# Stick-breaking mixer: the second half's value projection moves to banks 0 and 1 and is spread over the attention phase

A Trainium2 kernel in raw Bass, reviewed for correctness before it was run.

## The reference

~~~python
import math
import jax, jax.numpy as jnp
from jax import lax
import numpy as np
D_MODEL = 1024
BATCH = 1
SEQ = 256
DEPTH = 4
N_MIXERS = 3
BLK = 128
D_FF = 2816
PLE_DIM = 256
LN_EPS = 1e-5
ROPE_THETA = 10000.0
DEEPNORM_ALPHA = (2 * DEPTH) ** 0.25
DEEPNORM_BETA = (8 * DEPTH) ** -0.25
SB_HEADS = 16
SB_HEAD_DIM = 64
SWA_Q_HEADS = 16
SWA_KV_HEADS = 2
SWA_HEAD_DIM = 64
SWA_WINDOW = 128
DIL_HEADS = 16
DIL_HEAD_DIM = 64
DIL_GROUPS = ((128, 1), (512, 4), (2048, 16))
N_SB = (DEPTH + 2) // 3
N_SWA = (DEPTH + 1) // 3
N_DIL = DEPTH // 3
NEG_INF = -1e30
kernel_name = 'hybrid_interleaved_sb_swa_dilated_macaron'
def _layernorm(x, g, b):
    xf = x.astype(jnp.float32)
    mu = xf.mean(-1, keepdims=True)
    var = jnp.square(xf - mu).mean(-1, keepdims=True)
    y = (xf - mu) * lax.rsqrt(var + LN_EPS) * g.astype(jnp.float32) + b.astype(jnp.float32)
    return y.astype(x.dtype)
def _swiglu(x, w_in, w_out):
    gate, up = jnp.split(x @ w_in, 2, axis=-1)
    return (jax.nn.silu(gate) * up) @ w_out
def _rope_tables(seq, dh):
    pos = jnp.arange(seq, dtype=jnp.float32)
    inv = ROPE_THETA ** (-jnp.arange(0, dh, 2, dtype=jnp.float32) / dh)
    ang = pos[:, None] * inv[None, :]
    return jnp.cos(ang), jnp.sin(ang)
def _rope(x, cos, sin):
    xf = x.astype(jnp.float32)
    half = xf.shape[-1] // 2
    x1, x2 = xf[..., :half], xf[..., half:]
    c, s = cos[None, :, None, :], sin[None, :, None, :]
    return jnp.concatenate([x1 * c - x2 * s, x2 * c + x1 * s], axis=-1).astype(x.dtype)
def _banded_attention(q, k, v, max_dist, sinks):
    bsz, L, hq, dh = q.shape
    hk = k.shape[2]
    g = hq // hk
    lp = -(-L // BLK) * BLK
    pad = ((0, 0), (0, lp - L), (0, 0), (0, 0))
    nb = lp // BLK
    qb = jnp.pad(q, pad).astype(jnp.float32).reshape(bsz, nb, BLK, hk, g, dh)
    kb = jnp.pad(k, pad).astype(jnp.float32).reshape(bsz, nb, BLK, hk, dh)
    vb = jnp.pad(v, pad).astype(jnp.float32).reshape(bsz, nb, BLK, hk, dh)
    prev = ((0, 0), (1, 0), (0, 0), (0, 0), (0, 0))
    kk = jnp.concatenate([jnp.pad(kb, prev)[:, :-1], kb], axis=2)
    vv = jnp.concatenate([jnp.pad(vb, prev)[:, :-1], vb], axis=2)
    s = jnp.einsum('bnqhgd,bnkhd->bnhgqk', qb, kk) * (dh ** -0.5)
    qi = jnp.arange(BLK)[:, None]
    kj = jnp.arange(2 * BLK)[None, :]
    diff = BLK + qi - kj
    blk = jnp.arange(nb)[:, None, None]
    valid = (diff >= 0) & (diff <= max_dist) & ((blk > 0) | (kj >= BLK))
    s = jnp.where(valid[None, :, None, None], s, NEG_INF)
    m = s.max(-1)
    if sinks is not None:
        sink = sinks.astype(jnp.float32).reshape(hk, g)[None, None, :, :, None]
        m = jnp.maximum(m, sink)
        e = jnp.exp(s - m[..., None])
        den = e.sum(-1) + jnp.exp(sink - m)
    else:
        e = jnp.exp(s - m[..., None])
        den = e.sum(-1)
    lse = m + jnp.log(den)
    o = jnp.einsum('bnhgqk,bnkhd->bnqhgd', e / den[..., None], vv)
    o = o.reshape(bsz, lp, hq, dh)[:, :L]
    lse = lse.transpose(0, 1, 4, 2, 3).reshape(bsz, lp, hq)[:, :L]
    return o, lse
def _stick_breaking(q, k, v):
    bsz, S, H, dh = q.shape
    sp_len = -(-S // BLK) * BLK
    nb = sp_len // BLK
    qb = jnp.pad(q, ((0, 0), (0, sp_len - S), (0, 0), (0, 0))).astype(jnp.float32)
    qb = qb.reshape(bsz, nb, BLK, H, dh).transpose(1, 0, 3, 2, 4)
    kf = k.astype(jnp.float32)
    vf = v.astype(jnp.float32)
    kpos = jnp.arange(S)
    def block(args):
        qblk, n = args
        z = jnp.einsum('bhqd,bshd->bhqs', qblk, kf) * (dh ** -0.5)
        qpos = n * BLK + jnp.arange(BLK)
        causal = kpos[None, :] < qpos[:, None]
        sp = jnp.where(causal, jax.nn.softplus(z), 0.0)
        after = lax.cumsum(sp, axis=3, reverse=True) - sp
        a = jnp.where(causal, jnp.exp(jax.nn.log_sigmoid(z) - after), 0.0)
        return jnp.einsum('bhqs,bshd->bqhd', a, vf)
    o = lax.map(block, (qb, jnp.arange(nb)))
    return o.transpose(1, 0, 2, 3, 4).reshape(bsz, sp_len, H, dh)[:, :S].astype(q.dtype)
def _sb_mixer(x, w_in, w_out):
    bsz, S, _ = x.shape
    h = (x @ w_in).reshape(bsz, S, 3, SB_HEADS, SB_HEAD_DIM)
    o = _stick_breaking(h[:, :, 0], h[:, :, 1], h[:, :, 2])
    return o.reshape(bsz, S, SB_HEADS * SB_HEAD_DIM) @ w_out
def _swa_mixer(x, w_in, sinks, w_out, cos, sin):
    bsz, S, _ = x.shape
    nq = SWA_Q_HEADS * SWA_HEAD_DIM
    nkv = SWA_KV_HEADS * SWA_HEAD_DIM
    h = x @ w_in
    q = _rope(h[..., :nq].reshape(bsz, S, SWA_Q_HEADS, SWA_HEAD_DIM), cos, sin)
    k = _rope(h[..., nq:nq + nkv].reshape(bsz, S, SWA_KV_HEADS, SWA_HEAD_DIM), cos, sin)
    v = h[..., nq + nkv:].reshape(bsz, S, SWA_KV_HEADS, SWA_HEAD_DIM)
    o, _ = _banded_attention(q, k, v, SWA_WINDOW - 1, sinks)
    return o.reshape(bsz, S, nq).astype(x.dtype) @ w_out
def _dilated_mixer(x, w_in, w_out, cos, sin):
    bsz, S, _ = x.shape
    h = (x @ w_in).reshape(bsz, S, len(DIL_GROUPS), 3, DIL_HEADS, DIL_HEAD_DIM)
    outs, lses = [], []
    for gi, (win, dil) in enumerate(DIL_GROUPS):
        q = _rope(h[:, :, gi, 0], cos, sin)
        k = _rope(h[:, :, gi, 1], cos, sin)
        v = h[:, :, gi, 2]
        sp_len = -(-S // dil) * dil
        ls = sp_len // dil
        def strided(a):
            a = jnp.pad(a, ((0, 0), (0, sp_len - S), (0, 0), (0, 0)))
            return a.reshape(bsz, ls, dil, DIL_HEADS, DIL_HEAD_DIM).transpose(0, 2, 1, 3, 4).reshape(
                bsz * dil, ls, DIL_HEADS, DIL_HEAD_DIM)
        o, lse = _banded_attention(strided(q), strided(k), strided(v), win // dil, None)
        o = o.reshape(bsz, dil, ls, DIL_HEADS, DIL_HEAD_DIM).transpose(0, 2, 1, 3, 4).reshape(
            bsz, sp_len, DIL_HEADS, DIL_HEAD_DIM)[:, :S]
        lse = lse.reshape(bsz, dil, ls, DIL_HEADS).transpose(0, 2, 1, 3).reshape(bsz, sp_len, DIL_HEADS)[:, :S]
        outs.append(o)
        lses.append(lse)
    w = jax.nn.softmax(jnp.stack(lses), axis=0)
    o = jnp.einsum('gbsh,gbshd->bshd', w, jnp.stack(outs))
    return o.reshape(bsz, S, DIL_HEADS * DIL_HEAD_DIM).astype(x.dtype) @ w_out
def setup_inputs(seed: int = 0) -> dict:
    key = jax.random.key(seed)
    ks = jax.random.split(key, 18)
    f32 = jnp.float32
    def nrm(k, shape, scale):
        return jax.random.normal(k, shape, f32) * scale
    sb_w = SB_HEADS * SB_HEAD_DIM
    swa_in = (SWA_Q_HEADS + 2 * SWA_KV_HEADS) * SWA_HEAD_DIM
    swa_w = SWA_Q_HEADS * SWA_HEAD_DIM
    dil_in = len(DIL_GROUPS) * 3 * DIL_HEADS * DIL_HEAD_DIM
    dil_w = DIL_HEADS * DIL_HEAD_DIM
    return {
        'x': nrm(ks[0], (BATCH, SEQ, D_MODEL), 1.0),
        'p': nrm(ks[1], (DEPTH, BATCH, SEQ, PLE_DIM), 1.0),
        'ffn1_w_in': nrm(ks[2], (DEPTH, D_MODEL, 2 * D_FF), D_MODEL ** -0.5),
        'ffn1_w_out': nrm(ks[3], (DEPTH, D_FF, D_MODEL), D_FF ** -0.5 * DEEPNORM_BETA),
        'ffn2_w_in': nrm(ks[4], (DEPTH, D_MODEL, 2 * D_FF), D_MODEL ** -0.5),
        'ffn2_w_out': nrm(ks[5], (DEPTH, D_FF, D_MODEL), D_FF ** -0.5 * DEEPNORM_BETA),
        'ln_g': 1.0 + nrm(ks[6], (DEPTH, 3, D_MODEL), 0.02),
        'ln_b': nrm(ks[7], (DEPTH, 3, D_MODEL), 0.02),
        'sb_w_in': nrm(ks[8], (N_SB, D_MODEL, 3 * sb_w), D_MODEL ** -0.5),
        'sb_w_out': nrm(ks[9], (N_SB, sb_w, D_MODEL), sb_w ** -0.5 * DEEPNORM_BETA),
        'swa_w_in': nrm(ks[10], (N_SWA, D_MODEL, swa_in), D_MODEL ** -0.5),
        'swa_sinks': nrm(ks[11], (N_SWA, SWA_Q_HEADS), 0.5),
        'swa_w_out': nrm(ks[12], (N_SWA, swa_w, D_MODEL), swa_w ** -0.5 * DEEPNORM_BETA),
        'dil_w_in': nrm(ks[13], (N_DIL, D_MODEL, dil_in), D_MODEL ** -0.5),
        'dil_w_out': nrm(ks[14], (N_DIL, dil_w, D_MODEL), dil_w ** -0.5 * DEEPNORM_BETA),
        'ple_w_proj': nrm(ks[15], (DEPTH, PLE_DIM, D_MODEL), PLE_DIM ** -0.5),
        'ple_w_gate': nrm(ks[16], (DEPTH, D_MODEL, D_MODEL), D_MODEL ** -0.5),
    }
def reference(x, p, ffn1_w_in, ffn1_w_out, ffn2_w_in, ffn2_w_out, ln_g, ln_b,
              sb_w_in, sb_w_out, swa_w_in, swa_sinks, swa_w_out, dil_w_in, dil_w_out,
              ple_w_proj, ple_w_gate):
    S = x.shape[1]
    cos, sin = _rope_tables(S, SWA_HEAD_DIM)
    a = DEEPNORM_ALPHA
    for i in range(DEPTH):
        kind, j = i % N_MIXERS, i // N_MIXERS
        x = _layernorm(a * x + 0.5 * _swiglu(x, ffn1_w_in[i], ffn1_w_out[i]), ln_g[i, 0], ln_b[i, 0])
        if kind == 0:
            mix = _sb_mixer(x, sb_w_in[j], sb_w_out[j])
        elif kind == 1:
            mix = _swa_mixer(x, swa_w_in[j], swa_sinks[j], swa_w_out[j], cos, sin)
        else:
            mix = _dilated_mixer(x, dil_w_in[j], dil_w_out[j], cos, sin)
        x = _layernorm(a * x + mix, ln_g[i, 1], ln_b[i, 1])
        x = _layernorm(a * x + 0.5 * _swiglu(x, ffn2_w_in[i], ffn2_w_out[i]), ln_g[i, 2], ln_b[i, 2])
        x = x + jax.nn.sigmoid(x @ ple_w_gate[i]) * (p[i] @ ple_w_proj[i])
    return x
_drawn_inputs = setup_inputs
def setup_inputs(seed=0):
    import zlib
    import numpy as np
    out = dict(_drawn_inputs(seed))
    spreads = {}
    factors = {'swa_sinks': 24.833}
    for name, (base, spread) in spreads.items():
        noise = np.random.default_rng([zlib.crc32(name.encode()), seed]).standard_normal(out[name].shape)
        drawn = base * np.exp(spread * noise) if base else spread * noise
        out[name] = __import__('jax').numpy.asarray(drawn.astype(out[name].dtype))
    for name, factor in factors.items():
        out[name] = (out[name] * factor).astype(out[name].dtype)
    return out
~~~

## The kernel before

This version passed the check below.

Parts that the change does not touch are left out, as marked.

~~~python
from contextlib import ExitStack
import concourse.bass as bass
from concourse import mybir
F32 = mybir.dt.float32
F32R = mybir.dt.float32r
I32 = mybir.dt.int32
ALU = mybir.AluOpType
ACT = mybir.ActivationFunctionType
P = 128
D = 1024
S = 256
NT = S // P
DEPTH = 4
FF = 2816
PLE = 256
HD = 64
HALF = 8
PAIRS = HALF // 2
ALPHA = (2 * DEPTH) ** 0.25
EPS = 1e-5
NEG = -1e30
RING = 6
LEAD = 4
UW = 1024
BLK = 512
NJ = FF // BLK
DIL = ((128, 1), (512, 4), (2048, 16))
NG = len(DIL)
CONST = {}
# ... lines 30 to 34 left out
    _at += _n
CONST_W = _at
def mixer_of(l):
    return ("sb", "swa", "dil")[l % 3]
class Signal:
    def __init__(self, sem):
        self.sem, self.place = sem, {}
    def note(self, *key):
        self.place[key] = len(self.place) + 1
    def at(self, *key):
        return self.place[key]
def steps_of(l):
    kind = mixer_of(l)
    if kind == "swa":
        return [("q", 0, 0), ("kv", 0, 0), ("q", 1, 0), ("attn", 0, 0), ("attn", 1, 0)]
    steps = []
    for hh in range(2):
        for g in range(NG if kind == "dil" else 1):
            steps += [("q", hh, g), ("k", hh, g), ("v", hh, g)]
        steps.append(("attn", hh, 0))
    return steps
def bank_of(kind, what, hh):
    if kind == "swa":
        return {"q": (0, 2)[hh], "kv": 6}[what]
    return {"q": 0, "k": 2, "v": 6}[what]
def units_of(step):
    return 2 if step == "kv" else 4
def build_program(nc, A, out):
    ctx = ExitStack()
    with ctx:
        def sb(name, shape, dt=F32):
            return ctx.enter_context(nc.sbuf_tensor(name, shape, dt))
        raw = sb("raw", [P, RING, UW])
        wh = sb("wh", [P, RING, UW], F32R)
        wl = sb("wl", [P, RING, UW], F32R)
        x = sb("x", [P, NT, D])
        xh = sb("xh", [P, D // P, NT, P], F32R)
        xl = sb("xl", [P, D // P, NT, P], F32R)
        hth = sb("hth", [P, 6, NT, P], F32R)
        htl = sb("htl", [P, 6, NT, P], F32R)
        pth = sb("pth", [P, 2, NT, P], F32R)
        ptl = sb("ptl", [P, 2, NT, P], F32R)
        pin = sb("pin", [P, NT, PLE])
        gb = sb("gb", [P, 2, D])
        consts = sb("consts", [P, CONST_W])
        ident_r = sb("ident_r", [P, P], F32R)
        kill_r = sb("kill_r", [P, 2, P], F32R)
        rsum = sb("rsum", [P, NT, 2])
        nmean = sb("nmean", [P, NT, 1])
# ... lines 84 to 115 left out
        ps = ctx.enter_context(nc.psum_tensor("ps", [P, 8, BLK], F32))
# ... lines 117 to 128 left out
        def signal(name):
            return Signal(ctx.enter_context(nc.semaphore(name)))
        def semaphore(name):
            return ctx.enter_context(nc.semaphore(name))
        landed = [semaphore(f"landed{s}") for s in range(RING)]
        hi_done = semaphore("hi_done")
        lo_done = semaphore("lo_done")
        w_used = semaphore("w_used")
        x_landed = [semaphore(f"x_landed{t}") for t in range(NT)]
        i_landed = semaphore("i_landed")
        c_landed = semaphore("c_landed")
        g_landed = semaphore("g_landed")
        b_landed = semaphore("b_landed")
        p_landed = semaphore("p_landed")
        stored = [semaphore(f"stored{t}") for t in range(NT)]
        acc_ready = signal("acc_ready")
        t_ready = signal("t_ready")
        th_done = signal("th_done")
        tl_done = signal("tl_done")
        silu_done = signal("silu_done")
# ... lines 149 to 154 left out
        tok_done = signal("tok_done")
        v_done = signal("v_done")
        s_done = signal("s_done")
        e_done = signal("e_done")
# ... lines 159 to 166 left out
        own_act = semaphore("own_act")
        own_dve = semaphore("own_dve")
        mh_done = semaphore("mh_done")
        masks_done = semaphore("masks_done")
# ... lines 171 to 177 left out
        UNITS = u
        NST = len(stages)
        ends = {}
        def note_stream(key, i):
            for t in range(NT):
                for c in range(2):
                    t_ready.note(key, i, t, c), th_done.note(key, i, t, c), tl_done.note(key, i, t, c)
        note_stream("x", 0)
        for kind, l, i, u0, n in stages:
            if kind in ("ffn1", "ffn2"):
                for j in range(NJ + 1):
# ... lines 189 to 191 left out
                    silu_done.note(i, j), h_done.note(i, j)
                    t_ready.note("h", i, j), th_done.note("h", i, j), tl_done.note("h", i, j)
            elif kind == "mix":
                at = u0
                for what, hh, g in steps_of(l):
                    if what != "attn":
                        at += units_of(what)
                        ends[what, i, hh, g] = at
                        if what != "v":
                            tok_done.note(what, i, hh, g)
                            th_done.note(what, i, hh, g)
                            if (mixer_of(l), hh) != ("swa", 1):
                                t_ready.note(what, i, hh, g)
                        if what in ("v", "kv"):
                            v_done.note(i, hh, g)
                    elif mixer_of(l) == "sb":
                        for h in range(PAIRS):
# ... lines 209 to 244 left out
        def _(sp):
            st = {"u": 0}
            def load(src, rows, cols, ncol, base=None):
                u = st["u"]
                st["u"] += 1
                if u >= RING:
                    sp.wait_ge(lo_done, u - RING + 1 + (0 if base is None else base))
                nk = UW // ncol
                v = src.rearrange("(k p) n -> p k n", p=P)
# ... lines 254 to 292 left out
            for kind, l, i, u0, n in stages:
# ... lines 294 to 298 left out
                elif kind == "mix":
# ... lines 300 to 311 left out
                    y = [(k, c) for k in range(0, 8, 2) for c in range(2)]
                    for k, c in y[0:4] + sorted(y[4:8], key=lambda kc: kc[1]):
                        load(wout, k, c * BLK, BLK)
                else:
# ... lines 316 to 346 left out
        def _(act):
            st = {"u": 0, "own": 0}
            def own(ins):
                st["own"] += 1
                ins.then_inc(own_act, 1)
                act.wait_ge(own_act, st["own"])
            def split(n=1, loop=None):
                for _ in range(n):
                    u = st["u"]
# ... lines 356 to 363 left out
            def stream_t(key, i, t):
                for c in range(2):
                    wait(act, t_ready, key, i, t, c)
                    act.activation(xh[:, 4 * c:4 * c + 4, t, :], ps[:, 2 * t + c, :].rearrange("p (k m) -> p k m", m=P),
                                   ACT.Copy).then_inc(th_done.sem, 1)
            def hidden_t(i, j, n, at, dj=0):
                act.wait_ge(t_ready.sem, t_ready.at("h", i, j) + dj)
                for t in range(NT):
                    ins = act.activation(hth[:, at:at + n, t, :], ps[:, 2 + t, 0:n * P].rearrange("p (c m) -> p c m", m=P), ACT.Copy)
                ins.then_inc(th_done.sem, 1)
            def silu(i, j, n, dj=0):
                act.wait_ge(w_used, ends["gate", i, j] + 12 * dj)
# ... lines 376 to 395 left out
            def boundary(kind, i):
# ... lines 397 to 401 left out
                for t in range(NT):
# ... lines 403 to 405 left out
                    if i + 1 < NST:
                        if t == 0 and kind != "ple":
                            split(2)
                        stream_t("x", i + 1, t)
            def copy_t(kind, i, what, hh, g):
                wait(act, t_ready, what, i, hh, g)
                n = 2 if what == "kv" else 4
                dst = kT[:, g] if what != "q" else qT[:, hh if kind == "swa" else g]
                for t in range(NT):
                    ins = act.activation(dst[:, 0:n, t * P:(t + 1) * P],
                                         ps[:, 4 + t, 0:n * P].rearrange("p (c m) -> p c m", m=P), ACT.Copy)
                ins.then_inc(th_done.sem, 1)
            def softmax_half(kind, i, hh):
                ng = NG if kind == "dil" else 1
# ... lines 420 to 429 left out
                def evacuate(h):
                    for t in range(NT):
                        wait(act, t_ready, "e", i, hh, h, t)
                        bank, w = (1, 6)[t], of_tile(t, ng)
                        act.activation(eT.rearrange("p m q -> p (m q)")[:, w],
                                       ps[:, bank:bank + 2, :].rearrange("p b n -> p (b n)")[:, 0:w.stop - w.start],
                                       ACT.Copy).then_inc(eT_done.sem, 1)
                exps(0)
                for h in range(HALF):
                    if h + 1 < HALF:
                        exps(h + 1)
                    evacuate(h)
            def stick_half(i, hh):
                def logs(h):
                    wait(act, acc_ready, "z", i, hh, h)
                    if h >= 2:
                        wait(act, sp_done, i, hh, h - 2)
                    w = sw[:, h % 2]
                    own(act.activation(w, zpair(h), ACT.Abs))
                    own(act.activation(w, w, ACT.Exp, scale=-1.0))
                    act.activation(w, w, ACT.Ln, bias=1.0).then_inc(ln_done.sem, 1)
                def weights(h):
                    wait(act, cum_done, i, hh, h)
                    act.activation(sa[:, h % 2], zpair(h), ACT.Exp).then_inc(a_done.sem, 1)
                fill_split = split if hh == 0 else lambda: None
                for h in range(0, PAIRS, 2):
                    logs(h)
                    if h:
                        fill_split()
                    logs(h + 1)
                    fill_split()
                    weights(h)
                    if not h:
                        fill_split()
                    weights(h + 1)
            def mix(l, i):
                kind = mixer_of(l)
                u_out = ends["y", i] - 8
                late = []
                for what, hh, g in steps_of(l):
                    if what == "attn":
                        for step in late:
                            copy_t(kind, i, *step)
                        late = []
                        if hh == 1:
                            act.wait_ge(w_used, u_out)
                            wait(act, o_done, i)
                            act.activation(xh[:, 0:4], o, ACT.Copy).then_inc(th_done.sem, 1)
                        stick_half(i, hh) if kind == "sb" else softmax_half(kind, i, hh)
                        if (kind, hh) == ("swa", 0):
                            copy_t(kind, i, "q", 1, 0)
                        wait(act, acc_ready, "o", i, hh)
                        if hh == 0:
                            act.activation(o, oall, ACT.Copy).then_inc(o_done.sem, 1)
                        else:
                            act.activation(xh[:, 4:8], oall, ACT.Copy).then_inc(th_done.sem, 1)
                        continue
                    nu = units_of(what)
                    if kind == "sb" and (what, hh) == ("q", 1):
                        late = [(what, hh, g)]
                        continue
                    if kind == "swa":
                        split(nu)
                        if (what, hh) != ("q", 1):
                            late += [(what, hh, g)]
                        continue
                    split(nu - 1)
                    for step in late:
                        copy_t(kind, i, *step)
                    split(1)
                    late = [(what, hh, g)] if what != "v" else []
                split(4)
            def ple(i):
                split(2)
                wait(act, t_ready, "p", i)
                act.activation(pth[:], ps[:, 0, :].rearrange("p (c t m) -> p c t m", c=2, t=NT), ACT.Copy).then_inc(th_done.sem, 1)
                split(4)
                wait(act, acc_ready, "gate", i)
                sigmoid(i, 0)
            def sigmoid(i, t):
                act.activation(eg[:, t, :], ps[:, 4 + 2 * t:6 + 2 * t, :].rearrange("p c n -> p (c n)"),
                               ACT.Sigmoid).then_inc(sig_done.sem, 1)
            split(1)
            stream_t("x", 0, 0)
            split(3)
# ... lines 515 to 537 left out
        def _(dve):
# ... lines 539 to 555 left out
            def stream_t(key, i, t):
                for c in range(2):
                    wait(dve, th_done, key, i, t, c)
                    dve.tensor_tensor(xl[:, 4 * c:4 * c + 4, t, :], ps[:, 2 * t + c, :].rearrange("p (k m) -> p k m", m=P),
                                      xh[:, 4 * c:4 * c + 4, t, :].bitcast(F32), ALU.subtract).then_inc(tl_done.sem, 1)
            def hidden_t(i, j, n, at, dj=0):
                dve.wait_ge(th_done.sem, th_done.at("h", i, j) + dj)
                for t in range(NT):
                    ins = dve.tensor_tensor(htl[:, at:at + n, t, :], ps[:, 2 + t, 0:n * P].rearrange("p (c m) -> p c m", m=P),
# ... lines 565 to 640 left out
            def rotate(dst, bank, n, cs, t):
# ... lines 642 to 653 left out
                return ins
            def tokens(kind, what, i, hh, g):
                dve.wait_ge(w_used, ends[what, i, hh, g])
                pair = bank_of(kind, what, hh)
                if what in ("q", "k", "kv"):
                    for t in range(NT):
                        if kind == "sb":
                            if what == "q":
                                ins = dve.tensor_scalar(qk[:, t, :], ps[:, pair + t, :], HD ** -0.5, None, ALU.mult)
                            else:
                                ins = dve.tensor_copy(qk[:, t, :], ps[:, pair + t, :])
# ... lines 665 to 674 left out
                if what == "v":
                    ins = dve.tensor_copy(vv[:, g, :, :], ps[:, pair:pair + 2, :])
                    ins.then_inc(v_done.sem, 1)
                if what == "kv":
                    ins = dve.tensor_copy(vv[:, 0, :, 0:P], ps[:, pair:pair + 2, P:2 * P])
                    ins.then_inc(v_done.sem, 1)
            def softmax_half(kind, i, hh):
                ng = NG if kind == "dil" else 1
# ... lines 683 to 689 left out
                        z = ps[:, bank:bank + 2, :].rearrange("p b n -> p (b n)")[:, 0:w.stop - w.start]
                        low = nsink[:, hh * HALF + h:hh * HALF + h + 1] if kind == "swa" else -NEG
                        dve.tensor_tensor_reduce(sc[:, h % 3, w], z, const(kind)[:, w], -1.0, low, ALU.add, ALU.min,
                                                 nmx[:, 0, 2 * h + t:2 * h + t + 1]).then_inc(s_done.sem, 1)
                def normalize(h):
                    both = slice(2 * h, 2 * h + 2)
                    wait(dve, e_done, i, hh, h, 1)
                    if kind == "swa":
                        own(dve.tensor_tensor(nmx[:, 1, both], nmx[:, 1, both], nmx[:, 2, both], ALU.add))
                    own(dve.reciprocal(nmx[:, 3, both], nmx[:, 1, both]))
                    for t in range(NT):
                        w = of_tile(t, ng)
                        dve.tensor_scalar(sc[:, h % 3, w], sc[:, h % 3, w], nmx[:, 3, 2 * h + t:2 * h + t + 1], None,
                                          ALU.mult).then_inc(p_done.sem, 1)
                scores(0)
                scores(1)
                for h in range(HALF):
                    normalize(h)
                    if h + 2 < HALF:
                        scores(h + 2)
            def stick_half(i, hh):
                def soft(h):
                    wait(dve, ln_done, i, hh, h)
                    dve.scalar_tensor_tensor(ssp[:, h % 2], zpair(h), 0.0, sw[:, h % 2], ALU.max, ALU.add).then_inc(sp_done.sem, 1)
                fill_split = split if hh == 0 else lambda: None
                for h in range(0, PAIRS, 2):
                    soft(h)
                    if h:
                        fill_split()
                    soft(h + 1)
                    fill_split()
                    if not h:
                        fill_split()
            def mix(l, i):
                kind = mixer_of(l)
                for what, hh, g in steps_of(l):
                    if what == "attn":
                        if hh == 1:
                            wait(dve, th_done, "o", i, 0)
                            dve.tensor_tensor(xl[:, 0:4], o, xh[:, 0:4].bitcast(F32), ALU.subtract).then_inc(tl_done.sem, 1)
                        stick_half(i, hh) if kind == "sb" else softmax_half(kind, i, hh)
                        if hh == 1:
                            wait(dve, th_done, "o", i, 1)
                            dve.tensor_tensor(xl[:, 4:8], oall, xh[:, 4:8].bitcast(F32), ALU.subtract).then_inc(tl_done.sem, 1)
                        continue
                    if not (kind == "sb" and (what, hh) == ("q", 1)):
                        split(units_of(what))
                    tokens(kind, what, i, hh, g)
                split(4)
            def ple(i):
                split(2)
                wait(dve, th_done, "p", i)
                dve.tensor_tensor(ptl[:], ps[:, 0, :].rearrange("p (c t m) -> p c t m", c=2, t=NT), pth[:].bitcast(F32),
                                  ALU.subtract).then_inc(tl_done.sem, 1)
                split(4)
            split(1)
            stream_t("x", 0, 0)
            split(3)
            stream_t("x", 0, 1)
            for kind, l, i, u0, n in stages:
                assert st["u"] == u0 + LEAD, (kind, st["u"], u0)
                if i == 1:
                    dve.wait_ge(c_landed, 16)
                    dve.wait_ge(p_landed, 16)
                    own(dve.tensor_scalar(nsink[:], const("sink"), -1.0, None, ALU.mult))
                if kind in ("ffn1", "ffn2"):
                    ffn(i)
                elif kind == "mix":
                    mix(l, i)
# ... lines 759 to 763 left out
        def _(pe):
            st = {"u": 0}
            def three(out_, a_h, a_l, u, k, ncol, start, stop, cols=None):
                b_h = view(wh, u % RING, ncol)[:, k, :]
                b_l = view(wl, u % RING, ncol)[:, k, :]
# ... lines 769 to 771 left out
            def unit(u, t, bank, chunk0, ncol, ah, al, start, stop):
                nk = UW // ncol
                for k in range(nk):
                    ins = three(ps[:, bank, 0:ncol], ah[:, chunk0 + k, t, :], al[:, chunk0 + k, t, :], u, k, ncol,
                                start and k == 0, stop and k == nk - 1)
                return ins
            def ready(u, du=0):
                pe.wait_ge(lo_done, u + 1 + du)
            def run(items, by_tile, du=0, y=(), before=None):
                u = st["u"]
                st["u"] += len(items)
# ... lines 783 to 806 left out
            def stream_t(key, i, t):
                for c in range(2):
# ... lines 809 to 812 left out
                    transposes(x[:, t, :], 4, 2 * t + c, t, c * BLK).then_inc(t_ready.sem, 1)
            def y_items(nunits, ah, al, banks=lambda t, c: 4 + 2 * t + c, n0=0, chunk0=0, first=True, last=True):
                items = []
                for n in range(nunits):
                    k, c = n // 2, n % 2
                    items.append(lambda t, k=k, c=c: (banks(t, c), chunk0 + 2 * k, BLK, ah, al, first and k == 0,
                                                      last and k == nunits // 2 - 1))
                return items
            def col_items(pair, ncol, ah=xh, al=xl):
                nk = UW // ncol
                n = 8 // nk
                return [lambda t, m=m: (pair + t, m * nk, ncol, ah, al, m == 0, m == n - 1) for m in range(n)]
            def hidden_t(i, j, n, dj=0):
                pe.wait_ge(h_done.sem, h_done.at(i, j) + dj)
# ... lines 827 to 829 left out
            def opening(i, half1):
# ... lines 831 to 837 left out
                return f
            def closing(i, more=None):
                def f(t, n):
                    if more:
                        more(t, n)
                    if (t, n) == (1, 3) and i + 1 < NST:
                        stream_t("x", i + 1, 0)
                return f
            def ffn(i):
                run(col_items(0, BLK), True, before=opening(i, 2))
                run(col_items(2, BLK), False)
                def block_of(j, dj, first):
                    du = 12 * dj
                    g = col_items(0, BLK)
                    pe.wait_ge(silu_done.sem, silu_done.at(i, j - 1) + dj)
                    run(g[0:3], False, du=du)
                    hidden_t(i, j - 1, 4, dj)
                    run(g[3:4], False, du=du)
                    pe.wait_ge(tl_done.sem, tl_done.at("h", i, j - 1) + dj)
                    run(y_items(4, hth, htl, first=first, last=False), False, du=du)
                    run(col_items(2, BLK), False, du=du)
                block_of(1, 0, True)
                with pe.Fori(0, NJ - 2) as r:
                    block_of(2, r, False)
                st["u"] += 12 * (NJ - 3)
                g = col_items(0, 256)
                wait(pe, silu_done, i, NJ - 1)
                run(g[0:1], False)
                hidden_t(i, NJ - 1, 4)
                run(g[1:2], False)
                wait(pe, tl_done, "h", i, NJ - 1)
                run(col_items(2, 256), False)
                down = y_items(4, hth, htl, first=False, last=False)
                run(down[0:1], False)
                hidden_t(i, NJ, 2)
                run(down[1:2], False)
                last = y_items(2, hth, htl, chunk0=4, first=False)
                run([down[2], last[0], down[3], last[1]], True, y=(1, 3),
                    before=closing(i, lambda t, n: wait(pe, tl_done, "h", i, NJ) if (t, n) == (0, 1) else None))
            def attn_z(i, hh, h, t, ng, kc):
                pb = HD * (h % 2)
                for g in range(ng):
                    bank = 0 if t == 0 else 4 + (g * 256) // BLK
                    at = (g * (t + 1) * P) % BLK
                    ins = pe.matmul(ps[:, bank, at:at + (t + 1) * P],
                                    qT[pb:pb + HD, g if kc is None else hh, h // 2, t * P:(t + 1) * P],
                                    kT[pb:pb + HD, g, h // 2 if kc is None else kc, 0:(t + 1) * P], start=True, stop=True)
                ins.then_inc(acc_ready.sem, 1)
            def softmax_half(kind, i, hh, v_key):
                ng = NG if kind == "dil" else 1
                kc = None if kind == "dil" else hh
                def z(h):
                    for t in range(NT):
# ... lines 891 to 893 left out
                def tr(h):
# ... lines 895 to 897 left out
                    if (kind, hh, h) == ("swa", 0, HALF - 1):
                        head_t(kind, i, "q", 1, 0)
                def av(h):
                    for t in range(NT):
# ... lines 902 to 912 left out
                z(1)
                wait(pe, v_done, *v_key)
                if kind == "swa":
                    wait(pe, tok_done, "q", i, 1, 0)
# ... lines 917 to 925 left out
            def stick_half(i, hh, filler, v_key):
                def z(h):
                    for m in range(2):
                        pb = HD * m
                        q, k = qT[pb:pb + HD, 0, h, :], kT[pb:pb + HD, 0, h, :]
                        pe.matmul(zpair(h)[:, m, 0:S], k[:, 0:P], q, start=True, stop=False)
                        pe.matmul(zpair(h)[:, m, S:S + P], k[:, P:S], q[:, P:S], start=False, stop=False)
                        ins = pe.matmul(zpair(h)[:, m, :].rearrange("p (b q) -> p b q", q=P)[:, 0:3:2, :], ident_r[:], kill_r[:],
                                        start=False, stop=True)
                    ins.then_inc(acc_ready.sem, 1)
                def cum(h):
                    wait(pe, sp_done, i, hh, h)
                    for m in range(2):
                        pe.matmul(zpair(h)[:, m, :], const("lower"), ssp[:, h % 2, m, :], start=False, stop=False, skip_group_check=True)
                        ins = pe.matmul(zpair(h)[:, m, P:2 * P], const("ones"), ssp[:, h % 2, m, 2 * P:3 * P], start=False,
                                        stop=True, skip_group_check=True)
                    ins.then_inc(cum_done.sem, 1)
                def av(h):
                    wait(pe, a_done, i, hh, h)
                    for m in range(2):
                        a = sa[:, h % 2, m, :]
                        c = slice((2 * h + m) * HD, (2 * h + m + 1) * HD)
                        out_ = opair(2 * h)[HD * m:HD * (m + 1), :]
                        pe.matmul(out_, vv[:, 0, 0, c], a[:, 0:S], start=True, stop=False)
                        ins = pe.matmul(out_[:, P:S], vv[:, 0, 1, c], a[:, S:S + P], start=False, stop=True)
                    return ins
                def fill(h):
                    if filler:
                        run(filler[h:h + 1], False)
                if hh == 0:
                    pe.wait_ge(masks_done, 2)
                z(0)
                wait(pe, v_done, *v_key)
                z(1)
                fill(0)
                cum(0)
                fill(1)
                cum(1)
                av(0)
                z(2)
                fill(2)
                av(1)
                z(3)
                cum(2)
                fill(3)
                cum(3)
                av(2)
                av(3).then_inc(acc_ready.sem, 1)
            def head_t(kind, i, what, hh, g):
                wait(pe, tok_done, what, i, hh, g)
                for t in range(NT):
                    ins = transposes((kvt if what == "kv" else qk)[:, t, :], 2 if what == "kv" else 4, 4 + t, t)
                ins.then_inc(t_ready.sem, 1)
            def mix_swa(l, i):
                run(col_items(bank_of("swa", "q", 0), BLK), True, before=opening(i, 2))
                run(col_items(bank_of("swa", "kv", 0), 256), False)
                items = col_items(bank_of("swa", "q", 1), BLK)
                run(items[0:2], False)
                head_t("swa", i, "q", 0, 0)
                run(items[2:3], False)
                wait(pe, th_done, "q", i, 0, 0)
                head_t("swa", i, "kv", 0, 0)
                run(items[3:4], False)
                wait(pe, th_done, "kv", i, 0, 0)
                softmax_half("swa", i, 0, (i, 0, 0))
                wait(pe, th_done, "q", i, 1, 0)
                softmax_half("swa", i, 1, (i, 0, 0))
                project_out(i)
            def project_out(i):
                wait(pe, tl_done, "o", i, 0)
                y = y_items(8, xh, xl)
                run(y[0:4], False)
                wait(pe, tl_done, "o", i, 1)
                run([y[4], y[6], y[5], y[7]], True, y=(1, 3), before=closing(i))
            def mix(l, i):
                kind = mixer_of(l)
                if kind == "swa":
                    return mix_swa(l, i)
                pending = None
                steps = steps_of(l)
                first = True
                filled = False
                used = {}
                copied = None
                for what, hh, g in steps:
                    if what == "attn":
                        if pending:
                            if copied:
                                wait(pe, th_done, *copied)
                            head_t(kind, i, *pending)
                            copied = (pending[0], i, pending[1], pending[2])
                            pending = None
                        wait(pe, th_done, *copied)
                        v_key = i, hh, NG - 1 if kind == "dil" else 0
                        used = {}
                        if kind == "sb":
                            stick_half(i, hh, col_items(0, BLK) if hh == 0 else [], v_key)
                            if hh == 0:
                                used[0], pending, filled = ("q", i, 1, 0), ("q", 1, 0), True
                        else:
                            softmax_half(kind, i, hh, v_key)
                        continue
                    if filled:
                        filled = False
                        continue
                    pair = bank_of(kind, what, hh)
                    if pair == 2 and hh == 1 and g == 0:
                        if pending and kind == "sb":
                            head_t(kind, i, *pending)
                            copied = (pending[0], i, pending[1], pending[2])
                            pending = None
                        wait(pe, o_done, i)
                    if pair in used:
                        if pair == 6:
                            wait(pe, v_done, *used[pair])
                        else:
                            wait(pe, tok_done, *used[pair])
                    used[pair] = (i, hh, g) if what == "v" else (what, i, hh, g)
                    items = col_items(pair, BLK)
                    if first:
                        run(items, True, before=opening(i, 2))
                        first = False
                    else:
                        run(items[:-1], False)
                        if pending:
                            if copied:
                                wait(pe, th_done, *copied)
                            head_t(kind, i, *pending)
                            copied = (pending[0], i, pending[1], pending[2])
                            pending = None
                        run(items[-1:], False)
                    if what != "v":
                        pending = (what, hh, g)
                project_out(i)
            def ple(l, i):
                y = y_items(8, xh, xl)
                run(y[0:4], True, before=opening(i, 4))
                pe.wait_ge(p_landed, 16 * (l + 2))
                for t in range(NT):
# ... lines 1065 to 1067 left out
                wait(pe, tl_done, "x", i, 1, 1)
                run(y[4:6], False)
                pr = y_items(2, pth, ptl, banks=lambda t, c: 2 * t + c)
                wait(pe, tl_done, "p", i)
                run(y[6:8] + pr, True, y=(1, 2, 3), before=closing(i))
            pe.wait_ge(i_landed, 16)
            stream_t("x", 0, 0)
# ... lines 1075 to 1084 left out
def constants():
    import numpy as np
    t = np.zeros((P, CONST["sink"][0]), np.float32)
    def put(name, v):
        a, b = CONST[name]
        t[:, a:b] = v
    p, q = np.arange(P)[:, None], np.arange(P)[None, :]
    put("ident", p == q)
    put("lower", -1.0 * (p >= q))
    put("ones", -1.0)
    kill = np.where(p < q, 0.0, NEG)
    put("kill", np.concatenate([kill, kill], 1))
    key = np.arange(S)[None, :]
    def banded(ok):
        return [np.where(ok(t * P + p - key[:, 0:(t + 1) * P]), 0.0, NEG) for t in range(NT)]
    put("swa", np.concatenate(banded(lambda d: (d >= 0) & (d <= 127)), 1))
    per = [banded(lambda d, w=w, s=s: (d >= 0) & (d % s == 0) & (d // s <= w // s)) for w, s in DIL]
    put("dil", np.concatenate([m[t] for t in range(NT) for m in per], 1))
    pos = np.arange(S, dtype=np.float32)
    inv = np.float32(10000.0) ** (-np.arange(0, HD, 2, dtype=np.float32) / np.float32(HD))
    ang = (pos[:, None] * inv[None, :]).astype(np.float32)
    c, s = np.cos(ang), np.sin(ang)
    rows = lambda m: np.concatenate([m[0:P], m[P:S]], 1)
    for name, m in (("cq", c * HD ** -0.5), ("sq", s * HD ** -0.5), ("nsq", -s * HD ** -0.5), ("ck", c), ("sk", s), ("nsk", -s)):
        put(name, rows(m))
    return t
_INS = ['x', 'p', 'ffn1_w_in', 'ffn1_w_out', 'ffn2_w_in', 'ffn2_w_out', 'ln_g', 'ln_b', 'sb_w_in', 'sb_w_out',
        'swa_w_in', 'swa_sinks', 'swa_w_out', 'dil_w_in', 'dil_w_out', 'ple_w_proj', 'ple_w_gate']
def kernel(**inputs):
# ... lines 1114 to 1121 left out
    for name in _INS + ["consts"]:
        a = arrays[f"in_{name}"]
        aps[name] = nc.dram_tensor(f"in_{name}", a.shape, mybir.dt.from_np(a.dtype), kind="ExternalInput").ap()
    out = nc.dram_tensor("out_dram", (1, S, D), F32, kind="ExternalOutput").ap()
# ... lines 1126 to 1129 left out
~~~

## The change

In the stick-breaking layers, the second half of the heads has no projection work to fill the tensor engine while the softplus and exp chain runs. The change puts that half's value projection in banks 0 and 1, runs two of its four weight units before the attention, and hands the other two to `stick_half` as filler. The weight splits on the scalar and vector engines, the evacuation of v and the wait on `v_done` move to match. Banks 6 and 7 then no longer have to drain before `z(1)`, and v is needed only at `av(0)`.

~~~diff
--- before.py
+++ after.py
@@ -55,9 +55,9 @@
     return steps
 def bank_of(kind, what, hh):
     if kind == "swa":
         return {"q": (0, 2)[hh], "kv": 6}[what]
-    return {"q": 0, "k": 2, "v": 6}[what]
+    return {"q": 0, "k": 2, "v": 0 if (kind, hh) == ("sb", 1) else 6}[what]
 def units_of(step):
     return 2 if step == "kv" else 4
 def build_program(nc, A, out):
     ctx = ExitStack()
@@ -450,19 +450,22 @@
                     act.activation(w, w, ACT.Ln, bias=1.0).then_inc(ln_done.sem, 1)
                 def weights(h):
                     wait(act, cum_done, i, hh, h)
                     act.activation(sa[:, h % 2], zpair(h), ACT.Exp).then_inc(a_done.sem, 1)
-                fill_split = split if hh == 0 else lambda: None
-                for h in range(0, PAIRS, 2):
-                    logs(h)
-                    if h:
-                        fill_split()
-                    logs(h + 1)
-                    fill_split()
-                    weights(h)
-                    if not h:
-                        fill_split()
-                    weights(h + 1)
+                logs(0)
+                logs(1)
+                split(1)
+                weights(0)
+                split(1)
+                weights(1)
+                logs(2)
+                if hh == 0:
+                    split(1)
+                logs(3)
+                if hh == 0:
+                    split(1)
+                weights(2)
+                weights(3)
             def mix(l, i):
                 kind = mixer_of(l)
                 u_out = ends["y", i] - 8
                 late = []
@@ -486,8 +489,15 @@
                         continue
                     nu = units_of(what)
                     if kind == "sb" and (what, hh) == ("q", 1):
                         late = [(what, hh, g)]
+                        continue
+                    if kind == "sb" and (what, hh) == ("v", 1):
+                        split(1)
+                        for step in late:
+                            copy_t(kind, i, *step)
+                        late = []
+                        split(1)
                         continue
                     if kind == "swa":
                         split(nu)
                         if (what, hh) != ("q", 1):
@@ -710,17 +720,19 @@
             def stick_half(i, hh):
                 def soft(h):
                     wait(dve, ln_done, i, hh, h)
                     dve.scalar_tensor_tensor(ssp[:, h % 2], zpair(h), 0.0, sw[:, h % 2], ALU.max, ALU.add).then_inc(sp_done.sem, 1)
-                fill_split = split if hh == 0 else lambda: None
-                for h in range(0, PAIRS, 2):
-                    soft(h)
-                    if h:
-                        fill_split()
-                    soft(h + 1)
-                    fill_split()
-                    if not h:
-                        fill_split()
+                soft(0)
+                soft(1)
+                split(2)
+                if hh == 1:
+                    tokens("sb", "v", i, 1, 0)
+                soft(2)
+                if hh == 0:
+                    split(1)
+                soft(3)
+                if hh == 0:
+                    split(1)
             def mix(l, i):
                 kind = mixer_of(l)
                 for what, hh, g in steps_of(l):
                     if what == "attn":
@@ -730,8 +742,11 @@
                         stick_half(i, hh) if kind == "sb" else softmax_half(kind, i, hh)
                         if hh == 1:
                             wait(dve, th_done, "o", i, 1)
                             dve.tensor_tensor(xl[:, 4:8], oall, xh[:, 4:8].bitcast(F32), ALU.subtract).then_inc(tl_done.sem, 1)
+                        continue
+                    if kind == "sb" and (what, hh) == ("v", 1):
+                        split(2)
                         continue
                     if not (kind == "sb" and (what, hh) == ("q", 1)):
                         split(units_of(what))
                     tokens(kind, what, i, hh, g)
@@ -949,19 +964,21 @@
                         pe.matmul(out_, vv[:, 0, 0, c], a[:, 0:S], start=True, stop=False)
                         ins = pe.matmul(out_[:, P:S], vv[:, 0, 1, c], a[:, S:S + P], start=False, stop=True)
                     return ins
                 def fill(h):
-                    if filler:
-                        run(filler[h:h + 1], False)
+                    run(filler[h:h + 1], False)
                 if hh == 0:
                     pe.wait_ge(masks_done, 2)
                 z(0)
-                wait(pe, v_done, *v_key)
+                if hh == 0:
+                    wait(pe, v_done, *v_key)
                 z(1)
                 fill(0)
                 cum(0)
                 fill(1)
                 cum(1)
+                if hh == 1:
+                    wait(pe, v_done, *v_key)
                 av(0)
                 z(2)
                 fill(2)
                 av(1)
@@ -1007,8 +1024,17 @@
                 filled = False
                 used = {}
                 copied = None
                 for what, hh, g in steps:
+                    if (kind, what, hh) == ("sb", "v", 1):
+                        vitems = col_items(bank_of(kind, what, hh), BLK)
+                        wait(pe, th_done, *copied)
+                        run(vitems[0:1], False)
+                        head_t(kind, i, *pending)
+                        copied = (pending[0], i, pending[1], pending[2])
+                        pending = None
+                        run(vitems[1:2], False)
+                        continue
                     if what == "attn":
                         if pending:
                             if copied:
                                 wait(pe, th_done, *copied)
@@ -1018,9 +1044,9 @@
                         wait(pe, th_done, *copied)
                         v_key = i, hh, NG - 1 if kind == "dil" else 0
                         used = {}
                         if kind == "sb":
-                            stick_half(i, hh, col_items(0, BLK) if hh == 0 else [], v_key)
+                            stick_half(i, hh, col_items(0, BLK) if hh == 0 else vitems[2:4], v_key)
                             if hh == 0:
                                 used[0], pending, filled = ("q", i, 1, 0), ("q", 1, 0), True
                         else:
                             softmax_half(kind, i, hh, v_key)
~~~

## The check

The check is the build for the chip, then a run in the instruction-level simulator with its race detector on. The run must end, and the outputs must be finite and agree with the reference within bounds. The ways it can end:

A. it passes
B. a data race: two accesses to the same memory (SBUF, PSUM or DRAM) that nothing orders, a PSUM bank conflict among them
C. a semaphore race: a wait that different increments can meet, or an increment or clear that is not ordered with a wait and can change what the wait sees
D. deadlock or hang: instructions wait on each other for ever, whether the build finds the cycle, the simulator stops, or the run times out
E. NaN or inf turns up in an output or on the way
F. wrong values: finite, but they differ from the reference by more than the check allows
G. a read of memory that was never written or still holds another tile's data, or an access out of bounds
H. the build refuses the kernel: no space, an operand or instruction that the hardware rules do not allow, or a check of the builder such as low-precision accumulation
I. the chip stops the program with an error

## The review, before the run

Unit numbers below are relative to the mix stage's `u0`. An sb stage has 6 × 4 = 24 projection units (0 to 23) and 8 output units (24 to 31). The second half's q is units 12–15, k is 16–19, v is 20–23.

**First half.** With `hh == 0` the unrolled ACT and DVE `stick_half` give the old sequence exactly: `logs(0) logs(1) split weights(0) split weights(1) logs(2) split logs(3) split …`. The PE still waits on `v_done` before `z(1)`. Safe.

**Banks 0/1 for v.** The last contents are q of half 1, read by DVE `tokens`. The k step calls `head_t` for q, which waits on `tok_done`, before `vitems[0:1]` is issued. Safe.

**Banks 4/5.** `wait(pe, th_done, *copied)` covers the q copy before k is transposed. The wait at the start of "attn" covers the k copy before `z(0)`. Safe.

**Banks 6/7.** The last reader is `weights(3)` of half 0. `av(3)` waited on its `a_done`, so dropping the `v_done` wait before `z(1)` is safe. The v_done wait before `av(0)` still orders the `vv` read.

**Signal order.** `th_done` still counts q1, k1, o0, o1, and `v_done` still counts v0, v1. No wait is met by the wrong increment.

**Split counts.** At attn 1 both splitters stand at 22 + LEAD = 26, so units 22 and 23 are already split. The ring condition (RING = 6) is met for units 24 and 25 once `w_used` reaches 19 and 20, which k supplies. The two splits inside `stick_half` restore the total. Safe.

**xh and xl reuse, and `w_used`: the place of least trust.** Before its half-1 `stick_half`, ACT still executes `act.wait_ge(w_used, u_out)`, with `u_out = ends["y", i] - 8`. The definition of `ends["y", i]` is in an omitted part. Every other `ends` entry is an end position and y has 8 units, so it should be 32 and `u_out` 24. ACT therefore waits until all four v units are used. That was sound when all of v ran before the attention.

Now the PE runs only `vitems[0:1]` and `vitems[1:2]` first, which brings `w_used` to 22. Inside `stick_half` it issues `z(0)`, `z(1)`, then `fill(0)` (unit 22, `w_used` 23), then `cum(0)`, and only then `fill(1)` (unit 23, `w_used` 24).

`cum(0)` begins with `wait(pe, sp_done, i, hh, h)`. That signal comes from DVE `soft(0)`, which waits on `ln_done` from ACT `logs(0)`. `logs(0)` sits behind the ACT wait for 24. DVE is also held earlier, at `wait(dve, th_done, "o", i, 0)`, whose increment follows the same ACT wait.

The cycle is:
- ACT waits for `w_used` 24 while the count is 23.
- The PE cannot reach `fill(1)` until `cum(0)` gets `sp_done`.
- DVE cannot produce `sp_done` until ACT passes.

No other engine increments `w_used`, and each of these streams is in order. The cycle closes in layer 0, the first sb mixer.

The data hazard would allow a smaller threshold. `col_items(…, BLK)` gives each unit two chunks, so units 22 and 23 read chunks 4 to 7, while ACT overwrites only `xh[:, 0:4]`. A bound of 22 for sb would be enough, but no hunk touches `u_out` or the wait.

**Other failures before the stop.** No unordered access was found up to that point, because the `xh` and `xl` overwrites are exactly what is blocked. Shapes and dtypes are unchanged, and `tokens` for v reads `pair = 0` through `bank_of`. The numerics are unchanged.

Chances: A 4%, B 2%, C 1%, D 90%, E 0.5%, F 1%, G 0.5%, H 0.5%, I 0.5%.

Forecast: D

## The result

The version deadlocked.

~~~text
DeadlockException: Deadlock detected!
simulate(): machine quiescent with 54 timeline(s) still parked — deadlock:
  core 0 I-1750: parked on SemWait { wait: SyncWait { sync_type: semaphore, id: 127, ant_name: Some("ssq_done"), wait_mode: sem_ge_imm, wait_value: Some(3), wait_reg: None }, receive_overhead_ns: 35 }
  core 0 I-1752: parked on DeviceAcquire { device: Engine { engine: Pool, component: WAIT_STAGE }, role: OTHER, parts: DeviceParts { mask: 65535, mode: 0 } }
  core 0 I-1754: parked on DeviceAcquire { device: Engine { engine: Pool, component: WAIT_STAGE }, role: OTHER, parts: DeviceParts { mask: 65535, mode: 0 } }
  core 0 I-2201: parked on SemWait { wait: SyncWait { sync_type: semaphore, id: 108, ant_name: Some("w_used"), wait_mode: sem_ge_imm, wait_value: Some(90), wait_reg: None }, receive_overhead_ns: 4 }
  core 0 I-270: parked on SemWait { wait: SyncWait { sync_type: semaphore, id: 107, ant_name: Some("lo_done"), wait_mode: sem_ge_imm, wait_value: Some(93), wait_reg: None }, receive_overhead_ns: 0 }
  core 0 I-4682: parked on SemWait { wait: SyncWait { sync_type: semaphore, id: 120, ant_name: Some("th_done"), wait_mode: sem_ge_imm, wait_value: Some(19), wait_reg: None }, receive_overhead_ns: 7 }
  core 0 I-4684: parked on DeviceAcquire { device: Engine { engine: DVE, component: WAIT_STAGE }, role: OTHER, parts: DeviceParts { mask: 65535, mode: 0 } }
  core 0 I-4686: parked on DeviceAcquire { device: Engine { engine: DVE, component: WAIT_STAGE }, role: OTHER, parts: DeviceParts { mask: 65535, mode: 0 } }
  core 0 I-4688: parked on DeviceAcquire { device: Engine { engine: DVE, component: WAIT_STAGE }, role: OTHER, parts: DeviceParts { mask: 65535, mode: 0 } }
  core 0 I-4690: parked on DeviceAcquire { device: Engine { engine: DVE, component: WAIT_STAGE }, role: OTHER, parts: DeviceParts { mask: 65535, mode: 0 } }
  core 0 I-4692: parked on DeviceAcquire { device: Engine { engine: DVE, component: WAIT_STAGE }, role: OTHER, parts: DeviceParts { mask: 65535, mode: 0 } }
  core 0 I-4694: parked on DeviceAcquire { device: Engine { engine: DVE, component: WAIT_STAGE }, role: OTHER, parts: DeviceParts { mask: 65535, mode: 0 } }
  core 0 I-4696: parked on DeviceAcquire { device: Engine { engine: DVE, component: WAIT_STAGE }, role: OTHER, parts: DeviceParts { mask: 65535, mode: 0 } }
  core 0 I-4698: parked on DeviceAcquire { device: Engine { engine: DVE, component: WAIT_STAGE }, role: OTHER, parts: DeviceParts { mask: 65535, mode: 0 } }
  core 0 I-4706: parked on DeviceAcquire { de
~~~

## The repair

A later version passed the same check. Against the failing version:

~~~diff
--- before.py
+++ after.py
@@ -433,18 +433,22 @@
                         bank, w = (1, 6)[t], of_tile(t, ng)
                         act.activation(eT.rearrange("p m q -> p (m q)")[:, w],
                                        ps[:, bank:bank + 2, :].rearrange("p b n -> p (b n)")[:, 0:w.stop - w.start],
                                        ACT.Copy).then_inc(eT_done.sem, 1)
                 exps(0)
                 for h in range(HALF):
                     if h + 1 < HALF:
                         exps(h + 1)
                     evacuate(h)
+            def half0_out(i):
+                act.wait_ge(w_used, ends["y", i] - 8)
+                wait(act, o_done, i)
+                act.activation(xh[:, 0:4], o, ACT.Copy).then_inc(th_done.sem, 1)
             def stick_half(i, hh):
                 def logs(h):
                     wait(act, acc_ready, "z", i, hh, h)
                     if h >= 2:
                         wait(act, sp_done, i, hh, h - 2)
                     w = sw[:, h % 2]
                     own(act.activation(w, zpair(h), ACT.Abs))
                     own(act.activation(w, w, ACT.Exp, scale=-1.0))
                     act.activation(w, w, ACT.Ln, bias=1.0).then_inc(ln_done.sem, 1)
@@ -457,33 +461,32 @@
                 weights(0)
                 split(1)
                 weights(1)
                 logs(2)
                 if hh == 0:
                     split(1)
                 logs(3)
                 if hh == 0:
                     split(1)
+                else:
+                    half0_out(i)
                 weights(2)
                 weights(3)
             def mix(l, i):
                 kind = mixer_of(l)
-                u_out = ends["y", i] - 8
                 late = []
                 for what, hh, g in steps_of(l):
                     if what == "attn":
                         for step in late:
                             copy_t(kind, i, *step)
                         late = []
-                        if hh == 1:
-                            act.wait_ge(w_used, u_out)
-                            wait(act, o_done, i)
-                            act.activation(xh[:, 0:4], o, ACT.Copy).then_inc(th_done.sem, 1)
+                        if hh == 1 and kind != "sb":
+                            half0_out(i)
                         stick_half(i, hh) if kind == "sb" else softmax_half(kind, i, hh)
                         if (kind, hh) == ("swa", 0):
                             copy_t(kind, i, "q", 1, 0)
                         wait(act, acc_ready, "o", i, hh)
                         if hh == 0:
                             act.activation(o, oall, ACT.Copy).then_inc(o_done.sem, 1)
                         else:
                             act.activation(xh[:, 4:8], oall, ACT.Copy).then_inc(th_done.sem, 1)
                         continue
@@ -711,40 +714,44 @@
                         w = of_tile(t, ng)
                         dve.tensor_scalar(sc[:, h % 3, w], sc[:, h % 3, w], nmx[:, 3, 2 * h + t:2 * h + t + 1], None,
                                           ALU.mult).then_inc(p_done.sem, 1)
                 scores(0)
                 scores(1)
                 for h in range(HALF):
                     normalize(h)
                     if h + 2 < HALF:
                         scores(h + 2)
+            def half0_out(i):
+                wait(dve, th_done, "o", i, 0)
+                dve.tensor_tensor(xl[:, 0:4], o, xh[:, 0:4].bitcast(F32), ALU.subtract).then_inc(tl_done.sem, 1)
             def stick_half(i, hh):
                 def soft(h):
                     wait(dve, ln_done, i, hh, h)
                     dve.scalar_tensor_tensor(ssp[:, h % 2], zpair(h), 0.0, sw[:, h % 2], ALU.max, ALU.add).then_inc(sp_done.sem, 1)
                 soft(0)
                 soft(1)
                 split(2)
                 if hh == 1:
                     tokens("sb", "v", i, 1, 0)
                 soft(2)
                 if hh == 0:
                     split(1)
                 soft(3)
                 if hh == 0:
                     split(1)
+                else:
+                    half0_out(i)
             def mix(l, i):
                 kind = mixer_of(l)
                 for what, hh, g in steps_of(l):
                     if what == "attn":
-                        if hh == 1:
-                            wait(dve, th_done, "o", i, 0)
-                            dve.tensor_tensor(xl[:, 0:4], o, xh[:, 0:4].bitcast(F32), ALU.subtract).then_inc(tl_done.sem, 1)
+                        if hh == 1 and kind != "sb":
+                            half0_out(i)
                         stick_half(i, hh) if kind == "sb" else softmax_half(kind, i, hh)
                         if hh == 1:
                             wait(dve, th_done, "o", i, 1)
                             dve.tensor_tensor(xl[:, 4:8], oall, xh[:, 4:8].bitcast(F32), ALU.subtract).then_inc(tl_done.sem, 1)
                         continue
                     if kind == "sb" and (what, hh) == ("v", 1):
                         split(2)
                         continue
                     if not (kind == "sb" and (what, hh) == ("q", 1)):
~~~

## Which parts matter

Each of these was run through the same check:

- only the part of the repair at lines 442 to 442 (from `def stick_half(i, hh):`) of the failing version: deadlocked, as before
- only the part of the repair at lines 720 to 720 (from `def stick_half(i, hh):`) of the failing version: deadlocked, as before
- the repair without its part at lines 466 to 466 (from `weights(2)`) of the failing version: deadlocked, as before
- the repair without its part at lines 470 to 470 (from `u_out = ends["y", i] - 8`) of the failing version: passed the check
- the repair without its part at lines 735 to 741 (from `def mix(l, i):`) of the failing version: deadlocked, as before

## Why

**The fault.** The change moves v units 22 and 23 of the second half (counted from the start of the mix stage) out of the projection phase. They now come from `stick_half` as `fill(0)` and `fill(1)`. The scalar engine's early wait for all 24 projection units stayed in front of that `stick_half`: `u_out = ends["y", i] - 8` and `act.wait_ge(w_used, u_out)`.

**The number.** The visible PE code of `ffn` runs 8 + 12 + 36 + 10 = 66 units, so the first mix stage starts at unit 66. All its projections are used at 66 + 24 = 90. The message shows a wait on `w_used` for 90.

**The three streams at half 1, in code order:**
- PE: `vitems[0:1]`, `vitems[1:2]` (count 88), `z(0)`, `z(1)`, `fill(0)` (count 89), `cum(0)` with its wait on `sp_done`, then `fill(1)` (count 90).
- ACT: the wait for `w_used` 90, then the copy into `xh[:, 0:4]` that increments `th_done`, then `logs(0)`, which increments `ln_done`.
- DVE: `wait(dve, th_done, "o", i, 0)`, then the write of `xl[:, 0:4]`, then `soft(0)`, which increments `sp_done`.

ACT waits for `fill(1)`, which stands behind `cum(0)` on the PE. The PE waits at `cum(0)` for `soft(0)`, which stands behind DVE's wait. DVE waits for the ACT copy, which stands behind ACT's wait.

The DVE entry fits. `th_done` 19 is "o" of half 0 if the notes before it are 4 for stream x, 6 for h, 4 for the next x and 4 for q and k of both halves. The wait on `lo_done` for 93 also fits: 92 units are split, and 98 − 6 + 1 = 93 gates the load of unit 98. The printed message is cut off, so the PE's own parked wait is not shown. The Pool wait on `ssq_done` is not explained by visible code.

**What the repair does.** It keeps the bound of 90 and the copy, and moves both into `half0_out`. ACT calls it after `logs(3)`, and DVE calls its counterpart after `soft(3)`. By then ACT and DVE have supplied what `cum(0)` needs, so the PE can reach `fill(1)`. The overwrite of `xh` and `xl` still follows the last v unit, so this is a cure and not a silenced check.

**What the runs of parts decide:**
- Either definition of `half0_out` alone still deadlocks, because nothing calls it.
- Without the ACT call before `weights(2)` the run deadlocks. By the code, that run is a different stop: the copy is never made, so `th_done` is one short. The half-1 copy supplies 19, and DVE then waits for 20. Its message is not shown.
- Without lines 735 to 741, DVE keeps its wait before `stick_half`. ACT reaches the copy only after `weights(0)`, which needs `cum(0)`, which needs DVE's `soft(0)`. Moving ACT alone is therefore not enough.
- Without the deletion of `u_out` the check passes, so that line is tidying.

Keeping the early ACT call beside the new one was not run. Leaving the code in place and lowering the bound to `u_out - 2` for sb was also not run. By indices it should suffice: the two late units read chunks 4 to 7 of `xh` and `xl`, and the overwrite touches only 0 to 3.

## On a chip

The same hang is to be expected on a chip, because the cycle lies in the kernel's own semaphore waits and program order and not in a rule of the simulator. The Trainium skill, page "Debugging Trainium Hangs", lists an unsatisfiable set of semaphore waits among the causes of a hang and has a run that outlives the limit end as a timeout. No chip run is shown.

## The review in hindsight

The review was right in letter and cause. The deciding step was to follow a wait that no hunk touches, `act.wait_ge(w_used, u_out)`, and to count the PE against it: 22 units before `stick_half`, 23 after `fill(0)`, 24 only after `cum(0)`.

It inferred `u_out` = 24 from the other `ends` entries because the definition is left out. The message confirms this with 90 = 66 + 24. It also placed DVE at `wait(dve, th_done, "o", i, 0)`, ahead of `soft(0)`, and the parked `th_done` wait agrees. The part runs later showed that this second hold matters by itself: moving only the ACT side still deadlocks.

Its remark that "A bound of 22 for sb would be enough" follows from the chunk indices, but no run tested it. No step of the argument needs correcting.

## What to carry to other kernels

When work moves from before a phase into the middle of it, find every wait on that work's counter, unchanged lines included, and count what the producer has issued when the waiter stands there. If the missing increment comes after something the producer itself awaits from the waiter, the streams lock. When a wait is moved later, check also where other engines wait on its result and whether they hold back something that the moved wait needs: here moving only the ACT side still deadlocked.
